# A change to a kernel

A Trainium2 kernel in Tile. Each change is traced through the code before it is run; then its result is given, and at the end why.

## The inputs

From the reference program:

~~~python
D_MODEL = 1024
BATCH = 1
SEQ = 1024
DEPTH = 1
DEC_BATCH = 8
DEC_SEQ = 1
PAST_LEN = 4096
PAGE_SIZE = 128
POOL_WINDOWS = (2, 4, 8, 16)
POOL_GROUPS = len(POOL_WINDOWS)
POOL_GROUP_WIDTH = 128
POOL_WIDTH = POOL_GROUPS * POOL_GROUP_WIDTH
POOL_BUF = max(POOL_WINDOWS) - 1
N_HEADS = 8
N_KV_HEADS = 2
HEAD_DIM = 64
GROUP = N_HEADS // N_KV_HEADS
Q_WIDTH = N_HEADS * HEAD_DIM
KV_WIDTH = N_KV_HEADS * HEAD_DIM
WINDOW = 128
BLOCK = WINDOW
D_FF = ((8 * D_MODEL + 3 * 256 - 1) // (3 * 256)) * 256
IN_WIDTH = POOL_WIDTH + Q_WIDTH + 2 * KV_WIDTH + 2 * D_MODEL
EPS = 1e-6
NEG = -1e30
kernel_name = "gated_pool_swa_hybrid_step"
_drawn_inputs = setup_inputs
def setup_inputs(seed: int = 0) -> dict:
    key = jax.random.key(seed)
    ks = jax.random.split(key, 20)
    w_buf = min(WINDOW, PAST_LEN)
    f32 = jnp.float32
    def nrm(k, shape, scale):
        return jax.random.normal(k, shape, f32) * scale
    return {
        "x_prompt": nrm(ks[0], (BATCH, SEQ, D_MODEL), 1.0),
        "x_sample": nrm(ks[1], (DEC_BATCH, DEC_SEQ, D_MODEL), 1.0),
        "cache_k": nrm(ks[2], (DEPTH, DEC_BATCH, w_buf, N_KV_HEADS, HEAD_DIM), 1.0),
        "cache_v": nrm(ks[3], (DEPTH, DEC_BATCH, w_buf, N_KV_HEADS, HEAD_DIM), 1.0),
        "state_pool": nrm(ks[4], (DEPTH, DEC_BATCH, POOL_BUF, POOL_WIDTH), 1.0),
        "norm1": 1.0 + nrm(ks[5], (DEPTH, D_MODEL), 0.05),
        "w_in": nrm(ks[6], (DEPTH, D_MODEL, IN_WIDTH), D_MODEL ** -0.5),
        "q_norm": 1.0 + nrm(ks[7], (DEPTH, HEAD_DIM), 0.05),
        "k_norm": 1.0 + nrm(ks[8], (DEPTH, HEAD_DIM), 0.05),
        "sinks": nrm(ks[9], (DEPTH, N_HEADS), 0.5),
        "pool_mix_w": nrm(ks[10], (DEPTH, POOL_GROUPS, POOL_GROUP_WIDTH, POOL_GROUP_WIDTH), POOL_GROUP_WIDTH ** -0.5),
        "pool_scale": 1.0 + nrm(ks[11], (DEPTH, POOL_WIDTH), 0.1),
        "w_pool_proj": nrm(ks[12], (DEPTH, POOL_WIDTH, D_MODEL), POOL_WIDTH ** -0.5),
        "w_attn_proj": nrm(ks[13], (DEPTH, Q_WIDTH, D_MODEL), Q_WIDTH ** -0.5),
        "w_out": nrm(ks[14], (DEPTH, D_MODEL, D_MODEL), D_MODEL ** -0.5),
        "norm2": 1.0 + nrm(ks[15], (DEPTH, D_MODEL), 0.05),
        "w_gate": nrm(ks[16], (DEPTH, D_MODEL, D_FF), D_MODEL ** -0.5),
        "w_up": nrm(ks[17], (DEPTH, D_MODEL, D_FF), D_MODEL ** -0.5),
        "w_down": nrm(ks[18], (DEPTH, D_FF, D_MODEL), D_FF ** -0.5),
    }
def setup_inputs(seed=0):
    import zlib
    import numpy as np
    out = dict(_drawn_inputs(seed))
    spreads = {}
    factors = {'q_norm': 8.0, 'sinks': 31.828}
    for name, (base, spread) in spreads.items():
        noise = np.random.default_rng([zlib.crc32(name.encode()), seed]).standard_normal(out[name].shape)
        drawn = base * np.exp(spread * noise) if base else spread * noise
        out[name] = __import__('jax').numpy.asarray(drawn.astype(out[name].dtype))
    for name, factor in factors.items():
        out[name] = (out[name] * factor).astype(out[name].dtype)
    return out
~~~

## The kernel

This version passes the check below. Parts that the changes do not touch are left out, as marked.

~~~python
from contextlib import ExitStack, contextmanager
import concourse.bass as bass
import concourse.tile as tile
from concourse import mybir
from concourse.masks import make_identity
F32 = mybir.dt.float32
F32R = mybir.dt.float32r
I32 = mybir.dt.int32
AF = mybir.ActivationFunctionType
ALU = mybir.AluOpType
AX = mybir.AxisListType
PSUM = bass.MemoryType.PSUM
DRAM = bass.MemoryType.DRAM
P = 128
NS = 8
SEQ = 1024
NT = NS + SEQ
KD = 8
D_FF = 2816
NF = D_FF // P
NEG = -1e30
EPS = 1e-6
CH = ((0, 264), (264, 384), (648, 384))
CB = ((0, 1), (2, 3, 4), (5, 6, 7))
_TC = dict(schedule_with_timeline_sim=True)
FILLS = (2, 2, 2) + (1,) * 12 + (2, 3, 7)
NFG = sum(FILLS) - 16
ORDER = (("g", 4), ("e", 0), ("g", 5), ("e", 1), ("g", 6), ("e", 2), ("b", 0), ("b", 1), ("e", 3), ("b", 2), ("b", 3),
         ("b", 4), ("b", 5), ("g", 7), ("b", 6), ("b", 7))
HALF = ((slice(0, 64), slice(64, 128)), (slice(64, 128), slice(0, 64)))
HT, NQ = NT // 2, NT // 4
def hybrid_step(tc, x_prompt, x_sample, cache_k, cache_v, state_pool, norm1, w_in, q_norm, k_norm, sinks,
# ... lines 33 to 36 left out
    V, A, G, T, SP = nc.vector, nc.scalar, nc.gpsimd, nc.tensor, nc.sync
    def pool(name, bufs=1, side="left", **kw):
        es = ExitStack()
        p = es.enter_context(tc.tile_pool(name=name, bufs=bufs, side=side, reuse_waits="tile", **kw))
        return p, es
    def psum_pool(name, bufs):
        es = ExitStack()
        p = es.enter_context(tc.tile_pool(name=name, bufs=bufs, space=PSUM, reuse_waits="tile"))
        return p, es
    const, const_es = pool("const")
    wp, wp_es = pool("wp")
    tmp, tmp_es = pool("tmp", bufs=4)
    scr, scr_es = pool("scr", space=DRAM)
    def t516(name):
        return tmp.tile([P, HT], F32, tag="t512", name=name)
    def t512(name):
        return t516(name)[:, :512]
    warm = const.tile([P, 1], F32, name="warm")
    V.memset(warm, 1.0)
    A.activation(warm, warm, AF.Square)
    ident = const.tile([P, P], F32, name="ident")
    make_identity(nc, ident)
    ones = const.tile([P, P], F32, name="ones")
    G.memset(ones, 1.0)
    bones = const.tile([P, P], F32, name="bones")
# ... lines 62 to 64 left out
    mask = const.tile([P, 384], F32, name="mask")
    G.memset(mask, 0.0)
    G.affine_select(out=mask, in_=mask, pattern=[[1, 384]], base=0, channel_multiplier=-1,
                    compare_op=ALU.is_ge, fill=NEG)
    G.affine_select(out=mask, in_=mask, pattern=[[-1, 384]], base=128, channel_multiplier=1,
                    compare_op=ALU.is_ge, fill=NEG)
    icnt = const.tile([P, 16], F32, name="icnt")
    for i in range(16):
        G.memset(icnt[:, i:i + 1], 1.0 / (i + 1))
    bm64 = const.tile([64, 8], F32, name="bm64")
    G.memset(bm64, 1.0)
    G.affine_select(out=bm64, in_=bm64, pattern=[[-8, 8]], base=0, channel_multiplier=1,
                    compare_op=ALU.is_ge, fill=0.0)
    G.affine_select(out=bm64, in_=bm64, pattern=[[8, 8]], base=7, channel_multiplier=-1,
                    compare_op=ALU.is_ge, fill=0.0)
    sinkb = const.tile([P, 8], F32, name="sinkb")
    knb = const.tile([P, 64], F32, name="knb")
    sink64 = const.tile([64, 1], F32, name="sink64")
    def late_vectors():
        SP.dma_start(sinkb, sinks.broadcast_to([P, 8]))
        SP.dma_start(knb, k_norm.broadcast_to([P, 64]))
        for b in range(8):
            SP.dma_start(sink64[8 * b:8 * b + 8, :], sinks.rearrange("o h -> h o"))
    cols = const.tile([P, 22], F32, name="cols")
# ... lines 89 to 92 left out
    qn8 = const.tile([P, 1], F32, name="qn8")
    rq = const.tile([P, 8, 2, 4], F32, name="rq")
    ssq = const.tile([P, 8, 2, 4], F32, name="ssq")
    qks = const.tile([P, 5, NS], F32, name="qks")
    vst = const.tile([NS, P], F32, name="vst")
    def rsqrt(y, v, n, parts, e):
        a = const.tile([P, 40], F32, tag="rs_a", bufs=2, name="rs_a")[:parts, :n]
        e.tensor_scalar(y.bitcast(I32), v.bitcast(I32), -0.5, 1597463007.0, op0=ALU.mult, op1=ALU.add)
        for _ in range(3):
            e.tensor_mul(a, y, y)
            if e is V:
                V.scalar_tensor_tensor(a, a, -0.5, v, ALU.mult, ALU.mult)
                V.scalar_tensor_tensor(y, a, 1.5, y, ALU.add, ALU.mult)
            else:
                e.tensor_mul(a, a, v)
                e.tensor_scalar(a, a, -0.5, 1.5, op0=ALU.mult, op1=ALU.add)
                e.tensor_mul(y, y, a)
    def rstd_of(ss, n, inv, name, parts=P, e=G):
        v = const.tile([P, 40], F32, tag="rs_v", bufs=2, name="rs_v")[:parts, :n]
        y = const.tile([P, 40], F32, tag="rs_y", bufs=3, name=name)[:parts, :n]
        V.tensor_scalar(v, ss, inv, EPS, op0=ALU.mult, op1=ALU.add)
        rsqrt(y, v, n, parts, e)
        return y
    def wsplit(raw, nk, e=V, p=None, bufs=4):
        hi = (p or wp).tile([P, 4, P], F32R, tag="whi", bufs=bufs, name="whi")[:, :nk]
        lo = (p or wp).tile([P, 4, P], F32R, tag="wlo", bufs=bufs, name="wlo")[:, :nk]
        A.copy(hi, raw)
        e.tensor_sub(lo, raw, hi.bitcast(F32))
        return hi, lo
    def wraw(nk=4):
        return wp.tile([P, 4, P], F32, tag="wraw", bufs=3, name="wraw")[:, :nk]
    def wload(view, k0, k1, c0, e=V):
        us = []
        for k in range(k0, k1, 4):
            n = min(4, k1 - k)
            raw = wraw(n)
            SP.dma_start(raw, view[:, k:k + n, c0:c0 + P])
            us.append((n,) + wsplit(raw, n, e))
        return [(hi[:, i], lo[:, i]) for n, hi, lo in us for i in range(n)]
    def wload_q(j, e=V, p=None, bufs=4):
        us = []
        for k in range(0, 8, 4):
            raw = wraw()
            for half in range(2):
                c0 = 512 + 64 * (j + 4 * half)
                SP.dma_start(raw[:, :, 64 * half:64 * half + 64], win_v[:, k:k + 4, c0:c0 + 64])
            us.append(wsplit(raw, 4, e, p, bufs))
        return [(hi[:, i], lo[:, i]) for hi, lo in us for i in range(4)]
    def wload_q01():
        raws = []
        for half in range(2):
            raw = unit(u1, "qw")[:, :1024].rearrange("p (k c) -> p k c", k=8)
            SP.dma_start(raw, win_v[:, :, 512 + 256 * half:640 + 256 * half])
            raws.append(raw)
        return raws
    def wsplit_q01(raws, j, e=V):
        hi, lo = (unit(u1, x, F32R)[:, :1024].rearrange("p (k c) -> p k c", k=8) for x in ("qwh", "qwl"))
        for half in range(2):
            c = slice(64 * half, 64 * half + 64)
            A.copy(hi[:, :, c], raws[half][:, :, 64 * j:64 * j + 64])
            e.tensor_sub(lo[:, :, c], raws[half][:, :, 64 * j:64 * j + 64], hi[:, :, c].bitcast(F32))
        return [(hi[:, i], lo[:, i]) for i in range(8)]
    def wload_raw(view, c0):
        raw = unit(u1, "wr")[:, :1024].rearrange("p (k c) -> p k c", k=8)
        for k in (0, 4):
            SP.dma_start(raw[:, k:k + 4], view[:, k:k + 4, c0:c0 + P])
        return raw
    def wsplit2(raw, e=V):
        r = []
        for k in (0, 4):
            hi, lo = wsplit(raw[:, k:k + 4], 4, e)
            r += [(hi[:, i], lo[:, i]) for i in range(4)]
        return r
    def wload_attn(c0):
        raw = wraw()
        for half in range(2):
            SP.dma_start(raw[64 * half:64 * half + 64], wap_v[half][:, :, c0:c0 + P])
        hi, lo = wsplit(raw, 4)
        return [(hi[:, i], lo[:, i]) for i in range(4)]
    def mm(ps, ws, rhs):
        n = len(ws)
        for k, (wh, wl) in enumerate(ws):
            xh, xl = rhs(k)
            T.matmul(ps, lhsT=wh, rhs=xh, start=(k == 0), stop=False)
            T.matmul(ps, lhsT=wh, rhs=xl, start=False, stop=False)
            T.matmul(ps, lhsT=wl, rhs=xh, start=False, stop=(k == n - 1))
    def split(hi, lo, src, e=V):
        A.copy(hi, src)
        e.tensor_sub(lo, src, hi.bitcast(F32))
# ... lines 182 to 185 left out
    wg_v = w_gate[0].rearrange("(k p) c -> p k c", p=P)
    wu_v = w_up[0].rearrange("(k p) c -> p k c", p=P)
    wd_v = w_down[0].rearrange("(f p) c -> p f c", p=P)
    xscr = scr.tile([P, KD, NT], F32, name="xscr")
    def shift_caches():
        G.dma_start(new_k_sample[0][:, 0:127], cache_k[0][:, 1:128])
        G.dma_start(new_v_sample[0][:, 0:127], cache_v[0][:, 1:128])
        G.dma_start(new_pool_sample[0][:, 0:14], state_pool[0][:, 1:15])
    pend = []
    def defer(fn, n=1):
        pend.append([n, fn])
    def tick():
        for e in list(pend):
            e[0] -= 1
            if e[0] <= 0:
                pend.remove(e)
                e[1]()
    def flush():
        while pend:
            tick()
    u1, u1_es = pool("u1", bufs=28)
    def unit(p, name, dt=F32):
        return p.tile([P, NT], dt, tag="u", name=name)
    ps1, ps1_es = psum_pool("ps1", 8)
    def bank(name):
        return ps1.tile([P, 512], F32, tag="ps", name=name)
    hTh = [unit(u1, f"hTh{k}", F32R) for k in range(KD)]
    hTl = [unit(u1, f"hTl{k}", F32R) for k in range(KD)]
    QA, QB = [], []
# ... lines 215 to 221 left out
    VV = kvp.tile([P, 8, 4, 64], F32R, name="VV")
# ... lines 223 to 225 left out
        srcs = [(norm1, 0, 8), (norm2, 8, 8), (pool_scale, 16, 4)]
        for src, r, n in srcs:
            if r0 <= r < r1:
                SP.dma_start(rows[r - r0:r - r0 + n, :P], src.rearrange("o (r c) -> (o r) c", c=P))
        for half in range(2):
# ... lines 231 to 233 left out
        def rest():
            pc = bank("pc")
            T.transpose(pc[:, :r1 - r0], rows[:r1 - r0, :P], ident[:r1 - r0, :r1 - r0])
            V.tensor_copy(cols[:, r0:r1], pc[:, :r1 - r0])
            if r1 > 20:
                V.tensor_scalar(qn8, cols[:, 20:21], 0.125, None, op0=ALU.mult)
        return rest
    def norm_load(c):
        tiles = []
        if c == 0:
            xt = st.tile([NS, 1024], F32, name="xs")
# ... lines 245 to 253 left out
    def norm_stats(c, tiles, on_act):
        nt = len(tiles)
        ss = const.tile([P, 4], F32, tag="ss", bufs=2, name="ss")
        if c == 0:
            V.memset(ss, 1.0)
        for i, (n, off, xt) in enumerate(tiles):
            junk = st.tile([P, 1024], F32, tag="junk", bufs=2, name="junk")
# ... lines 261 to 268 left out
    def behind(*key):
        a, v = turned[key]
        with tc.issue_after(a.ins), tc.issue_after(v.ins):
            yield
    def turn(c, tiles, k):
# ... lines 274 to 280 left out
        def keep(e=A):
            xT = st.tile([P, 384], F32, tag="xT", bufs=8, name="xT")[:, :N]
            if e is A:
                A.copy(xT, pt[:, :N])
            else:
                V.tensor_copy(xT, pt[:, :N])
            SP.dma_start(xscr[:, k, c0:c0 + N], xT)
        return keep
    def spread_of(c, rstd, pb):
        N, nb, o = CH[c][1], len(CB[c]), (NS if c == 0 else 0)
        dg = t512("dg")
        if o:
            V.tensor_scalar(dg[:, :o], ident[:, :o], rstd[:, 0:1], None, op0=ALU.mult)
        V.tensor_mul(dg[:, o:N].rearrange("p (b t) -> p b t", t=P), ident.unsqueeze(1).broadcast_to([P, nb, P]),
                     rstd[:, (1 if o else 0):].unsqueeze(2).broadcast_to([P, nb, P]))
        T.matmul(pb[:, :N], lhsT=ones, rhs=dg[:, :N], start=True, stop=True)
    def norm_bc(c, rstd):
        c0, N = CH[c]
        pb = bank("pb")
        spread_of(c, rstd, pb)
        A.copy(bc1[:, c0:c0 + N], pb[:, :N])
    def bc_of(c):
        return bc1[:, CH[c][0]:CH[c][0] + CH[c][1]]
    def rhs_of(hi, lo, c):
        c0, N = CH[c]
        return lambda k: (hi[k][:, c0:c0 + N], lo[k][:, c0:c0 + N])
    def group(ws, hi, lo, c, ps):
        ps = ps[:, :CH[c][1]]
        mm(ps, ws, rhs_of(hi, lo, c))
        return ps
    def do_k(ws, c):
        N, nb, o = CH[c][1], len(CB[c]), (NS if c == 0 else 0)
        b0 = CB[c][0]
        ps = group(ws, hTh, hTl, c, bank("pk"))
        def rest():
# ... lines 316 to 319 left out
            def token_major():
# ... lines 321 to 325 left out
                ss = const.tile([P, 8], F32, tag="kss", bufs=2, name="kss")[:, :2 * nb]
# ... lines 327 to 337 left out
                def back():
                    pt2 = bank("pk2")[:, :nb * P]
                    for i in range(nb):
                        T.transpose(pt2[:, i * P:(i + 1) * P], kt[:, i * P:(i + 1) * P], ident)
                    sl = slice(b0 * P, (b0 + nb) * P)
                    for kv, (d, e) in enumerate(HALF):
                        A.activation(Kh[kv][d, sl], pt2[d], AF.Copy, scale=knc[d])
                        V.scalar_tensor_tensor(Kl[d, sl], pt2[d], knc[d], Kh[kv][d, sl].bitcast(F32),
                                               ALU.mult, ALU.subtract)
                        G.tensor_copy(Kh[kv][e, sl], Kh[kv][d, sl])
# ... lines 348 to 351 left out
    def do_v(ws, c):
        N, nb, o = CH[c][1], len(CB[c]), (NS if c == 0 else 0)
        b0 = CB[c][0]
        ps = group(ws, hTh, hTl, c, bank("pv"))
# ... lines 356 to 375 left out
        return rest
    def do_q(ws, c, j, bank, last=False):
        c0, N = CH[c]
        nb, o, b0 = len(CB[c]), (NS if c == 0 else 0), CB[c][0]
# ... lines 380 to 382 left out
        ps = group(ws, hTh, hTl, c, bank("pq"))
# ... lines 384 to 395 left out
            def stats():
                pt = bank("pqt")[:, :nb * P]
                for i in range(nb):
                    T.transpose(pt[:, i * P:(i + 1) * P], sq[:, o + i * P:o + (i + 1) * P], ident)
                V.reduce_sum(ssq[:, b0:b0 + nb, :, j], pt.rearrange("p (b g d) -> p b g d", g=2, d=64), axis=AX.X)
                if last:
                    r = rstd_of(ssq[:, b0:b0 + nb].rearrange("p b g j -> p (b g j)"), nb * 8, 1.0 / 64, "rstdq")
                    V.tensor_copy(rq[:, b0:b0 + nb].rearrange("p b g j -> p (b g j)"), r)
# ... lines 404 to 414 left out
    keep = []
# ... lines 416 to 483 left out
    at, at_es = pool("at", bufs=2, side="right")
    ps2, ps2_es = psum_pool("ps2", 1)
    u = [unit(u1, f"uu{g}") for g in range(4)]
    def ptile(tag, name):
        return ps2.tile([P, 512], F32, tag=tag, bufs=2, name=name)
# ... lines 489 to 491 left out
    def att_scores(b, kv):
        q0 = NS + P * b
        d = HALF[kv][0]
        k0 = P * max(b - 1, 0)
        mk = mask[:, 0:256] if b else mask[:, 128:384]
        a = Att()
        a.pr = pr = at.tile([P, 4, 256], F32, tag="p", bufs=3, name="pr")
        mx = at.tile([P, 4], F32, tag="mx", bufs=3, name="mx")
        nm = at.tile([P, 4], F32, tag="nm", bufs=3, name="nm")
        dn = at.tile([P, 4], F32, tag="dn", bufs=3, name="dn")
        es = at.tile([P, 4], F32, tag="es", bufs=3, name="es")
        q_all = (QA, QB)[kv]
        kh = Kh[kv][:, k0:k0 + 256]
# ... lines 505 to 532 left out
    def att_transpose(b, kv, a):
        a.ph, a.pl = {}, {}
        for hf in range(min(b + 1, 2)):
            pt = ptile("t", "pt")
            for j in range(4):
                T.transpose(pt[:, P * j:P * j + P], a.pr[:, j, P * hf:P * hf + P], ident)
            a.ph[hf] = at.tile([P, 512], F32R, tag="ph", bufs=3, name="ph")
            a.pl[hf] = at.tile([P, 512], F32R, tag="pl", bufs=3, name="pl")
            split(a.ph[hf], a.pl[hf], pt)
# ... lines 542 to 548 left out
        py = ptile("y", "py")
# ... lines 550 to 561 left out
    sums = const.tile([P, 4, 8], F32, name="sums")
    def pool_state():
        sm = t512("sps")
        SP.dma_start(sm[:120], state_pool[0].rearrange("b t c -> (b t) c"))
        pt = ptile("t", "pts")
        for g in range(4):
            T.transpose(pt[:, 120 * g:120 * g + 120], sm[:120, P * g:P * g + P], ident[:120, :120])
        stT = pt[:, 0:480].rearrange("p (g b t) -> p g b t", g=4, b=8)
        for g in range(4):
            V.reduce_sum(sums[:, g], stT[:, g, :, 16 - (2 << g):15], axis=AX.X)
    def u_group(g, c):
        c0, N = CH[c]
        if c == 0:
            wu_[0] = wload(win_v, 0, 8, P * g)
        ps = group(wu_[0], hTh, hTl, c, ptile("mm", "pu"))
        V.tensor_mul(u[g][:, c0:c0 + N], ps, bc_of(c))
        tick()
    wu_ = [None]
    def pool_means(g):
# ... lines 581 to 591 left out
        src = ug[:, NS:NT]
# ... lines 593 to 600 left out
        hd = const.tile([P, 16], F32, tag="hd", bufs=2, name="hd")[:, :w]
# ... lines 602 to 610 left out
    def sample_attention():
        sm = at.tile([P, 40], F32, tag="sm", bufs=1, name="sqs")
# ... lines 613 to 654 left out
        mx = at.tile([64, 4], F32, tag="smx", bufs=1, name="smx")
# ... lines 656 to 663 left out
        z = at.tile([64, 8], F32, tag="sz", bufs=1, name="sz")
# ... lines 665 to 693 left out
    if True:
        wqs[3] = wload_q(3)
        bank_q[0] = bq = lambda name: ptile("mm" if name == "pq" else "t", name)
        do_q(wqs[3], 0, 3, bq, True)()
        def q_fill(j, c, load, last=False):
            if load:
                wqs[j] = wload_q(j)
            do_q(wqs[j], c, j, bq, last)()
        fill = [lambda a=a: q_fill(*a) for a in ((3, 1, False), (2, 1, False, True),
                                                 (2, 2, False), (3, 2, True, True))]
        fill += [lambda g=g, c=c: u_group(g, c) for g in range(4) for c in range(3)]
        wg = [None]
        def gate_fill(m, c):
            if c == 0:
                wg[0] = wload(win_v, 0, 8, 2304 + P * m)
                if m > 1:
                    tm.append(unit(kp, f"t{m}"))
            ps = group(wg[0], hTh, hTl, c, ptile("mm", "pg0"))
            V.tensor_mul(tm[m][:, CH[c][0]:CH[c][0] + CH[c][1]], ps, bc_of(c))
            tick()
        fill += [lambda m=m, c=c: gate_fill(m, c) for m in range(8) for c in range(3)][:NFG]
        flush()
        pool_state()
        sample = sample_attention()
        units = [(b, kv) for b in range(8) for kv in range(2)]
        live = {}
        for i, nf in enumerate(FILLS):
            if i < 16:
                live[i] = att_scores(*units[i])
            for _ in range(nf):
                fill.pop(0)()
            if not nf:
                tick()
            if 0 <= i - 1 < 16:
# ... lines 728 to 732 left out
        for _ in sample:
# ... lines 734 to 737 left out
    kvp_es.close()
    u2, u2_es = pool("u2", bufs=7, side="right")
    ps3, ps3_es = psum_pool("ps3", 8)
    def bank3(name):
        return ps3.tile([P, 512], F32, tag="p2" if name == "po" else "ps", bufs=2 if name == "po" else 6, name=name)
    with tc.issue_after(live[15].ins.ins):
        shift_caches()
    Eh, El = [], []
    raw = wraw()
    SP.dma_start(raw, pool_mix_w[0].rearrange("g c d -> c g d"))
    mh, ml = wsplit(raw, 4)
    def mix(g):
        for c in range(3):
            c0, N = CH[c]
            ps = bank3("pm")[:, :N]
            mm(ps, [(mh[:, g], ml[:, g])], lambda k: (Eh[g][:, c0:c0 + N], El[g][:, c0:c0 + N]))
            A.activation(Eh[g][:, c0:c0 + N], ps, AF.Copy, scale=psc[g])
            V.scalar_tensor_tensor(El[g][:, c0:c0 + N], ps, psc[g], Eh[g][:, c0:c0 + N].bitcast(F32),
                                   ALU.mult, ALU.subtract)
    def gate(col0, m, out, ws=None, c_from=0):
        ws = ws or wload(win_v, 0, 8, col0 + P * m)
        for c in range(c_from, 3):
            c0, N = CH[c]
            ps = group(ws, hTh, hTl, c, bank3("pg"))
            V.tensor_mul(out[:, c0:c0 + N], ps, bc_of(c))
            A.activation(out[:, c0:c0 + N], out[:, c0:c0 + N], AF.Sigmoid)
            tick()
# ... lines 765 to 768 left out
    def attn_gate(m):
        if m == len(tm):
            tm.append(unit(kp if m < 5 else u2 if m < 6 else u1, f"t{m}"))
        gate(2304, m, tm[m], wg[0] if m * 3 < NFG else None, max(NFG - m * 3, 0))
    def attn_proj(m):
        ws = wload_attn(P * m)
        for c in range(3):
            c0, N = CH[c]
            ps = group(ws, QA, QB, c, bank3("pa"))
            V.tensor_mul(tm[m][:, c0:c0 + N], ps, tm[m][:, c0:c0 + N])
            tick()
    for what, m in ORDER:
        if what == "e":
            with tc.issue_after(live[15].yv.ins):
                pool_means(m)
        elif what == "g":
            attn_gate(m)
        elif what == "b":
            attn_proj(m)
    wscr = [scr.tile([P, 2, 4, P], F32, name=f"w{i}") for i in range(14)]
    def first_pair():
        for o, view in ((0, wg_v), (7, wu_v)):
            def load(kh, m):
                w = wraw()
                SP.dma_start(w, view[:, 4 * kh:4 * kh + 4, P * m:P * m + P])
                return w
            def keep(i, w):
                for a, part in enumerate(wsplit(w, 4)):
                    SP.dma_start(wscr[o + i][:, a], part.bitcast(F32))
            w = load(0, 0)
            keep(0, w)
            yield
            b12 = load(0, 1)
            V.tensor_sub(w, b12, w)
            keep(4, w)
            yield
            b22 = load(1, 1)
            keep(6, b22)
            yield
            V.tensor_sub(b12, b22, b12)
            keep(3, b12)
            yield
            V.tensor_sub(w, b22, w)
            keep(1, w)
            yield
            b21 = load(1, 0)
            keep(2, b21)
            yield
            V.tensor_sub(w, b21, w)
            keep(5, w)
            yield
    pre = first_pair()
    sg = []
    for m in range(8):
        sg.append(unit(u1, f"sg{m}"))
        gate(1280, m, sg[m])
        for _ in range(2):
# ... lines 826 to 829 left out
    for m in range(8):
        ws = wload(wpp_v, 0, 4, P * m)
        Mh.append(unit(u1, "mh", F32R))
        Ml.append(unit(u1, "ml", F32R))
        for c in range(3):
            c0, N = CH[c]
# ... lines 836 to 844 left out
    def dbank(name):
        return pd.tile([P, 2, 512], F32, tag="d", name=name)
    x2scr = scr.tile([P, KD, 2, 2, NQ], F32, name="x2scr")
    sscr = [[scr.tile([P, 2, 2, NQ], F32, name=f"s{i}_{kp}") for kp in range(6)] for i in range(7)]
    mw, mw_es = pool("mw", side="right")
    xb, xb_es = pool("xb", side="right")
    xa, xa_es = pool("xa", side="right")
    def quarter(t, s):
        return slice(HT * t + NQ * s, HT * t + NQ * s + NQ)
    XG, acc = [], []
    for s, p in enumerate((xa, xb)):
        XG.append(p.tile([P, 2, KD, NQ], F32, name=f"xg{s}"))
        acc.append(p.tile([P, 2, NQ], F32, name=f"acc{s}"))
    def wide(name):
        return mw.tile([P, 1024], F32, tag="raw", bufs=4, name=name)
    def out_proj(s, m):
# ... lines 861 to 863 left out
        SP.dma_start(x2, xs)
        ps = dbank("pw")
        for t in range(2):
            mm(ps[:, t, :NQ], ws, lambda k: (Mh[k][:, quarter(t, s)], Ml[k][:, quarter(t, s)]))
        V.tensor_add(x2, ps[:, :, :NQ], x2)
        SP.dma_start(x2scr[:, m, :, s], x2)
        if m == 0:
# ... lines 871 to 880 left out
    NG = 86
    def norm_scale(s):
        pst = dbank("pst")
        parts = [x.rearrange("p t c -> p (t c)") for x in (acc[s], last[s])]
        for i in range(6):
            for n, a in enumerate(parts):
                T.matmul(pst[:NG, 0, 2 * i:2 * i + 2], lhsT=a[:, NG * i:NG * i + NG], rhs=ones[:, 0:2],
                         start=(n == 0), stop=(n == 1))
        rstd = rstd_of(pst[:NG, 0, 0:12:2], 6, 1.0 / 1024, "rstd2", parts=NG, e=V)
        dg = t516("dg2")[:NG].rearrange("p (i c) -> p i c", i=6)
        V.tensor_mul(dg, ident[:NG, :NG].unsqueeze(1).broadcast_to([NG, 6, NG]),
                     rstd.unsqueeze(2).broadcast_to([NG, 6, NG]))
        yield
        pb = dbank("pb3")
        for t in range(2):
            T.matmul(pb[:, t, :NQ], lhsT=ones[:NG], rhs=dg[:, 3 * t:3 * t + 3].rearrange("p i c -> p (i c)"),
                     start=True, stop=True)
        for kh, t in ((0, 0), (1, 0), (0, 1), (1, 1)):
            x = XG[s][:, t, 4 * kh:4 * kh + 4]
            V.tensor_mul(x, x, pb[:, t, :NQ].unsqueeze(1).broadcast_to([P, 4, NQ]))
        yield
    def combos(s, out):
        B = lambda t, kh: XG[s][:, t, 4 * kh:4 * kh + 4].rearrange("p k c -> p (k c)")
        a11, a12, a21, a22 = B(0, 0), B(0, 1), B(1, 0), B(1, 1)
        def parts(i, src):
            hi, lo = unit(u1, f"c{i}h", F32R), unit(u1, f"c{i}l", F32R)
            split(hi, lo, src)
            out[i] = [x.rearrange("p (k c) -> p k c", k=4) for x in (hi, lo)]
        s1, s2 = unit(u1, "s1"), unit(u1, "s2")
        V.tensor_add(s1, a21, a22)
        parts(1, a11)
        yield
        V.tensor_sub(s2, s1, a11)
        parts(2, a12)
        yield
        V.tensor_sub(a21, a11, a21)
        parts(6, s2)
        yield
        V.tensor_sub(a12, a12, s2)
        parts(7, a21)
        yield
        parts(5, s1)
        yield
        parts(4, a22)
        yield
        parts(3, a12)
        yield
    def chain(*gens):
        for g in gens:
            yield from g
# ... lines 931 to 936 left out
        for _ in range((1, 0, 1, 1, 2, 2, 1, 1)[m]):
# ... lines 938 to 940 left out
    mt = [m0]
    def half(name):
        return mt[0].tile([P, 2, NQ], F32, tag="h", name=name)
    nth = [0]
    def wparts(src):
        if nth[0] is None:
            return wsplit(src, 4)
        nth[0] += 1
        return wsplit(src, 4) if nth[0] % 5 else wsplit(src, 4, p=mw, bufs=1)
    def wtemp(name):
        return wp.tile([P, 4, P], F32, tag="wraw", bufs=3, name=name)
    def wblocks(view, c0):
        r = []
        for kh in range(2):
            raw = wide("raw").rearrange("p (k m c) -> p k m c", k=4, m=2)
            SP.dma_start(raw.rearrange("p k m c -> p k (m c)"), view[:, 4 * kh:4 * kh + 4, c0:c0 + 2 * P])
            r += [raw[:, :, 0], raw[:, :, 1]]
        b11, b12, b21, b22 = r
        t1, t2, t3 = (wtemp(x) for x in ("t1", "t2", "t3"))
        V.tensor_sub(t1, b12, b11)
        V.tensor_sub(t2, b22, t1)
        yield wparts(b11)
        yield wparts(t2)
        yield wparts(b21)
        V.tensor_sub(t3, b22, b12)
        yield wparts(t3)
        yield wparts(t1)
        V.tensor_sub(t2, b21, t2)
        yield wparts(t2)
        yield wparts(b22)
    def triple(ps, wh, wl, ah, al, start, stop):
        T.matmul(ps, lhsT=wh, rhs=ah, start=start, stop=False, skip_group_check=True)
        T.matmul(ps, lhsT=wh, rhs=al, start=False, stop=False, skip_group_check=True)
        T.matmul(ps, lhsT=wl, rhs=ah, start=False, stop=stop, skip_group_check=True)
    def strassen(ws, streams, out):
        sl = slice(streams[0], streams[-1] + 1)
        def bank(name):
            return dbank(name)[:, sl, :NQ]
        def prod(i, ps, start, stop):
            wh, wl = next(ws)
            for n, s in enumerate(streams):
                ah, al = hc[s][i]
                for k in range(4):
                    triple(ps[:, n], wh[:, k], wl[:, k], ah[:, k], al[:, k], start and k == 0, stop and k == 3)
        x = bank("px")
        prod(1, x, True, True)
        s1, t16, t167 = out.temps()
        s1, t16, t167 = s1[:, sl], t16[:, sl], t167[:, sl]
        A.copy(s1, x)
        yield
        y = bank("py")
        prod(6, y, True, True)
        V.tensor_add(t16, y, s1)
        yield
        prod(2, x, False, True)
        out.block(0, 0, x, None, sl)
        yield
        prod(7, y, False, True)
        V.tensor_add(t167, y, s1)
        yield
        z = bank("pz")
        prod(5, z, True, True)
        out.block(1, 1, z, t167, sl)
        yield
        prod(4, y, False, True)
        out.block(1, 0, y, s1, sl)
        yield
        prod(3, z, False, True)
        out.block(0, 1, z, t16, sl)
        yield
    class Gate:
        def __init__(self):
            self.g11 = half("g11")
            self.t = None
        def temps(self):
            if self.t is None:
                self.t = [half(x) for x in ("g21", "g12", "g22")]
                self.g = {(0, 0): self.g11, (1, 0): self.t[0], (0, 1): self.t[1], (1, 1): self.t[2]}
            return self.t
        def block(self, t, m, ps, add, sl):
            g = self.g[t, m][:, sl]
            if add is None:
                A.activation(g, ps, AF.Silu)
            else:
                V.tensor_add(g, ps, add)
                A.activation(g, g, AF.Silu)
    class Up:
        def __init__(self, gate):
            self.gate = gate
        def temps(self):
            return [half(x) for x in ("us1", "ut16", "ut167")]
        def block(self, t, m, ps, add, sl):
            g = self.gate.g[t, m][:, sl]
            if add is None:
                V.tensor_mul(g, ps, g)
            else:
                V.tensor_add(add, ps, add)
                V.tensor_mul(g, add, g)
    def save(p, g, sl):
        def put(i, a):
            SP.dma_start(sscr[i - 1][p // 2][:, p % 2, sl], a[:, sl])
        def comb(op, o, a, b):
            op(o[:, sl], a[:, sl], b[:, sl])
        a11, a12, a21, a22 = g[0, 0], g[0, 1], g[1, 0], g[1, 1]
        put(1, a11)
        s1, s2, s4 = half("fs1"), half("fs2"), half("fs4")
        comb(V.tensor_add, s1, a21, a22)
        put(4, a22)
        put(5, s1)
        comb(V.tensor_sub, s2, s1, a11)
        put(6, s2)
        comb(V.tensor_sub, a21, a11, a21)
        put(7, a21)
        put(2, a12)
        comb(V.tensor_sub, s4, a12, s2)
        put(3, s4)
    norm = chain(norm_scale(1), combos(1, hc[1]))
    def kept(o, in_units):
        for i in range(7):
            if in_units:
                u = unit(u1, "wk", F32R)
                SP.dma_start(u[:, :1024].bitcast(F32), wscr[o + i].rearrange("p a k c -> p (a k c)"))
                u = u[:, :1024].rearrange("p (a k c) -> p a k c", a=2, k=4)
                yield u[:, 0], u[:, 1]
            else:
                r = [wp.tile([P, 4, P], F32R, tag=t, bufs=4, name=t) for t in ("whi", "wlo")]
                for a in range(2):
                    SP.dma_start(r[a].bitcast(F32), wscr[o + i][:, a])
                yield r
    for n, (p, streams) in enumerate([(0, [0])] + [(p, [0, 1]) for p in range(1, 11)] + [(0, [1])]):
        g = Gate()
        u_ = Up(g)
        for i, _ in enumerate(chain(strassen(wblocks(wg_v, 2 * P * p) if p else kept(0, n), streams, g),
                                    strassen(wblocks(wu_v, 2 * P * p) if p else kept(7, n), streams, u_))):
            if n == 0 and i in (1, 4, 5, 6, 7, 8, 9, 10, 11):
                next(norm)
        if n == 0:
            for _ in norm:
                pass
        save(p, g.g, slice(streams[0], streams[-1] + 1))
        if n == 1:
            m0_es.close()
            xb_es.close()
            m1, m1_es = pool("m1", bufs=16, side="right")
            mt[0] = m1
    KPS = (1, 2, 3, 4, 5, 0)
    KKS = [kk for kp in KPS for kk in (2 * kp, 2 * kp + 1) if kk < 11]
    TAIL = KKS[-3:]
    def srcs(i, r):
        for kp in KPS:
            n = 2 if kp < 5 else 1
            raw = unit(u1, "ar")
            SP.dma_start(raw[:, :HT * n], sscr[i - 1][kp][:, :n].rearrange("p k s c -> p (k s c)"))
            hi, lo = unit(u1, "ah", F32R), unit(u1, "al", F32R)
            split(hi[:, :HT * n], lo[:, :HT * n], raw[:, :HT * n])
            for k in range(n):
                r[2 * kp + k] = [x[:, HT * k:HT * k + HT].rearrange("p (s c) -> p s c", s=2) for x in (hi, lo)]
            yield
    def wd_row(f, m, dst):
        SP.dma_start(dst.rearrange("p j c -> p (j c)"), wd_v[:, f, 512 * m:512 * m + 512])
        return dst
    def dtemp(name):
        return Y["w"].tile([P, 4, P], F32, tag="wd", bufs=4, name=name)
    H1, H2 = {}, {}
    def keep(h, kk):
        if kk % 2 == 0:
            u = unit(u1, "H")[:, :1024].rearrange("p (k j c) -> p k j c", k=2, j=4)
            h[kk], h[kk + 1], h["pair", kk] = u[:, 0], u[:, 1], u
        return h[kk]
    def operand(i, kk):
        k0, k1 = 2 * kk, 2 * kk + 1
        if i == 1:
            return wd_row(k0, 0, keep(H1, kk))
        if i == 2:
            return wd_row(k1, 0, dtemp("d21"))
        if i == 6:
            w = wd_row(k0, 1, dtemp("d12"))
            h2 = wd_row(k1, 1, keep(H2, kk))
            V.tensor_sub(h2, h2, w)
            V.tensor_add(H1[kk], H1[kk], h2)
            return H1[kk]
        if i == 7:
            return H2[kk]
        if i == 4:
            w = wd_row(k1, 0, dtemp("d21"))
            V.tensor_sub(w, w, H1[kk])
            return w
        if i == 5:
            w = dtemp("t1")
            wd_row(k1, 1, H2[kk])
            V.tensor_sub(w, H2[kk], H1[kk])
            return w
    def down(i, ps, start, stop, mid=None):
        r = {}
        a = srcs(i, r)
        def one(j, kk, w):
            for s in range(2):
                triple(ps[j][:, s, :NQ], w[0][:, j], w[1][:, j], r[kk][0][:, s], r[kk][1][:, s],
                       start and kk == KKS[0], stop and kk == KKS[-1])
        tail = {}
        for kk in KKS:
            if kk not in r:
                next(a)
            w = wparts(operand(i, kk))
            if kk in TAIL:
                tail[kk] = w
            else:
                for j in range(4):
                    one(j, kk, w)
            if mid and kk == KKS[5]:
                mid()
        for j in range(4):
            for kk in TAIL:
                one(j, kk, tail[kk])
    def residual(t, m):
        r = []
        for j in range(4):
            y = half(f"y{t}{m}")
            SP.dma_start(y, x2scr[:, 4 * m + j, t])
            r.append(y)
        return r
    def store(f, t, y):
        y = y.rearrange("p s c -> p (s c)")
        po = dbank("po")
        small, n = (slice(0, NS), NS) if t == 0 else (slice(0, 4), 4)
        cs = [NS, NS + P, NS + 2 * P, HT - P] if t == 0 else [4 + P * b for b in range(4)]
        for b, c in enumerate(cs):
            T.transpose(po[:, 0, P * b:P * b + P], y[:, c:c + P], ident)
        T.transpose(po[:n, 1, 0:P], y[:, small], ident)
        ob, o2 = t512("ob3"), t512("ys")
        A.copy(ob, po[:, 0])
        V.tensor_copy(o2[:n, :P], po[:n, 1, 0:P])
        cols_ = slice(P * f, P * f + P)
        if t == 0:
            SP.dma_start(y_sample[:, 0, cols_], o2[:NS, :P])
            SP.dma_start(y_prompt[0, 0:3 * P, cols_].rearrange("(b p) c -> p b c", p=P),
                         ob[:, :3 * P].rearrange("p (b c) -> p b c", c=P))
            SP.dma_start(y_prompt[0, 3 * P:508, cols_], ob[4:, 3 * P:])
        else:
            SP.dma_start(y_prompt[0, 508:512, cols_], o2[:4, :P])
            SP.dma_start(y_prompt[0, 512:1024, cols_].rearrange("(b p) c -> p b c", p=P),
                         ob.rearrange("p (b c) -> p b c", c=P))
    J = range(4)
    Y = {}
    x = [dbank("dx") for _ in J]
    def residuals():
        m1_es.close()
        mw_es.close()
        md, es = pool("md", bufs=18, side="right")
        mt[0] = md
        Y["w"] = md
        for t, m in ((0, 1), (1, 1), (1, 0), (0, 0)):
            Y[t, m] = residual(t, m)
        Y["es"] = es
    nth[0] = None
    down(1, x, True, True, residuals)
    y12, y22, y21, y11 = Y[0, 1], Y[1, 1], Y[1, 0], Y[0, 0]
    for j in J:
        s1 = half("ds1")
        A.copy(s1, x[j][:, :, :NQ])
        for y in (y12, y22, y21):
            G.tensor_add(y[j], y[j], s1)
    down(2, x, False, True)
    for j in J:
        V.tensor_add(y11[j], x[j][:, :, :NQ], y11[j])
    y = [dbank("dy") for _ in J]
    down(6, y, True, True)
    for j in J:
        V.tensor_add(y12[j], y[j][:, :, :NQ], y12[j])
    down(7, y, False, True)
    for j in J:
        V.tensor_add(y22[j], y[j][:, :, :NQ], y22[j])
    down(4, y, False, True)
    for j in J:
        V.tensor_add(y21[j], y[j][:, :, :NQ], y21[j])
    z = [dbank("dz") for _ in J]
    down(5, z, True, True)
    for j in J:
        V.tensor_add(y22[j], z[j][:, :, :NQ], y22[j])
    a = {}
    for _ in srcs(3, a):
        pass
    def full(j):
        return [(4 * m + j, t, yy[j]) for t, m, yy in ((0, 0, y11), (1, 0, y21), (1, 1, y22))]
    def part(j):
        return [(4 + j, 0, y12[j])]
    todo = full(0) + full(1) + part(0) + full(2) + part(1) + full(3) + part(2)
    for j in J:
        for kg in range(3):
            n = min(4, 11 - 4 * kg)
            wh, wl = (wp.tile([P, 4, P], F32R, tag=t, bufs=4, name=t) for t in ("whi", "wlo"))
            for q in range(0, n, 2):
                k = min(2, n - q)
                kk = 4 * kg + q
                src = H2["pair", kk][:, :k, j]
                split(wh[:, q:q + k], wl[:, q:q + k], src)
            for k in range(n):
                kk = 4 * kg + k
                ah, al = a[kk]
                for s in range(2):
                    triple(z[j][:, s, :NQ], wh[:, k], wl[:, k], ah[:, s], al[:, s], False, kk == 10)
                if j and kk % 2:
                    store(*todo.pop(0))
        V.tensor_add(y12[j], z[j][:, :, :NQ], y12[j])
    store(*part(3)[0])
    flush()
    for e in (Y["es"], pd_es, u1_es, scr_es, tmp_es, wp_es, const_es):
        e.close()
_INS = ["x_prompt", "x_sample", "cache_k", "cache_v", "state_pool", "norm1", "w_in", "q_norm", "k_norm", "sinks",
        "pool_mix_w", "pool_scale", "w_pool_proj", "w_attn_proj", "w_out", "norm2", "w_gate", "w_up", "w_down"]
_OUTS = [(1, 1024, 1024), (8, 1, 1024), (1, 1, 128, 2, 64), (1, 1, 128, 2, 64), (1, 1, 15, 512),
         (1, 8, 128, 2, 64), (1, 8, 128, 2, 64), (1, 8, 15, 512)]
def kernel(**inputs):
    import numpy as _np
    import concourse.bacc as _bacc
    from concourse.bass_utils import run_bass_kernel_spmd as _run
    nc = _bacc.Bacc("TRN2", target_bir_lowering=False, num_devices=1)
    arrays, args = {}, []
    for name in _INS:
        a = _np.ascontiguousarray(inputs[name])
        arrays[f"in_{name}_dram"] = a
        args.append(nc.dram_tensor(f"in_{name}_dram", a.shape, mybir.dt.from_np(a.dtype), kind="ExternalInput").ap())
    for i, shape in enumerate(_OUTS):
        args.append(nc.dram_tensor(f"out_{i}_dram", shape, F32, kind="ExternalOutput").ap())
    with tile.TileContext(nc, schedule_with_timeline_sim=True) as tc:
        hybrid_step(tc, *args)
    r = _run(nc, [arrays], core_ids=[0])
    return tuple(r.results[0][f"out_{i}_dram"] for i in range(len(_OUTS)))
~~~

## The check

Each version is built for the chip and then run in the instruction-level simulator with its race detector on. The run must end, and the outputs must be finite and agree with the reference within bounds. A version can fail by a data race, a semaphore race, a deadlock, NaN or inf, wrong values, a read of memory that it has not written, or a refusal by the build. The simulator fills memory that was never written with NaN and refuses most reads of bytes that still belong to an earlier tile. Tile gives a tile its slot at its first write; tiles of one tag take their slots in the order in which the code first writes them, while other ready work may be reordered; a deadlock over slots is found when the kernel is built. The race detector takes semaphore waits and drains, with what follows from them, as order. Queue order serves between TensorE's matmuls and transposes, except in the row-tile case below; on another engine it does not order a compute instruction's write after an earlier compute instruction's read, whatever the distance. It also counts as data races, when nothing orders them, two engines on one PSUM bank and 32-partition quadrant, reads included; two matmuls from different row tiles of one tiling mode into one bank and quadrant; and two Pool instructions in which different Q7 cores both read or both write the same 16 partitions, the cores being counted from each operand's start partition. A wait on an engine's compute instruction covers its earlier compute instructions. Most reads of SBUF or PSUM bytes last written under another tensor's name are refused, padding included.

## Change 1, to the kernel above

~~~diff
--- before.py
+++ after.py
@@ -785,16 +785,20 @@
             attn_gate(m)
         elif what == "b":
             attn_proj(m)
-    wscr = [scr.tile([P, 2, 4, P], F32, name=f"w{i}") for i in range(14)]
+    wscr = [scr.tile([P, 2, 4, P], F32, name=f"w{i}") for i in range(7)]
+    tscr = {i: scr.tile([P, 4, P], F32, name=f"t{i}") for i in (1, 3, 4, 5)}
     def first_pair():
-        for o, view in ((0, wg_v), (7, wu_v)):
+        for up, view in enumerate((wg_v, wu_v)):
             def load(kh, m):
                 w = wraw()
                 SP.dma_start(w, view[:, 4 * kh:4 * kh + 4, P * m:P * m + P])
                 return w
             def keep(i, w):
-                for a, part in enumerate(wsplit(w, 4)):
-                    SP.dma_start(wscr[o + i][:, a], part.bitcast(F32))
+                if not up:
+                    for a, part in enumerate(wsplit(w, 4)):
+                        SP.dma_start(wscr[i][:, a], part.bitcast(F32))
+                elif i in tscr:
+                    SP.dma_start(tscr[i], w)
             w = load(0, 0)
             keep(0, w)
             yield
@@ -1055,23 +1059,28 @@
         comb(V.tensor_sub, s4, a12, s2)
         put(3, s4)
     norm = chain(norm_scale(1), combos(1, hc[1]))
-    def kept(o, in_units):
+    def kept_gate(early):
         for i in range(7):
-            if in_units:
+            if i < early:
+                r = [wp.tile([P, 4, P], F32R, tag=t, bufs=4, name=t) for t in ("whi", "wlo")]
+                for a in range(2):
+                    SP.dma_start(r[a].bitcast(F32), wscr[i][:, a])
+                yield r
+            else:
                 u = unit(u1, "wk", F32R)
-                SP.dma_start(u[:, :1024].bitcast(F32), wscr[o + i].rearrange("p a k c -> p (a k c)"))
+                SP.dma_start(u[:, :1024].bitcast(F32), wscr[i].rearrange("p a k c -> p (a k c)"))
                 u = u[:, :1024].rearrange("p (a k c) -> p a k c", a=2, k=4)
                 yield u[:, 0], u[:, 1]
-            else:
-                r = [wp.tile([P, 4, P], F32R, tag=t, bufs=4, name=t) for t in ("whi", "wlo")]
-                for a in range(2):
-                    SP.dma_start(r[a].bitcast(F32), wscr[o + i][:, a])
-                yield r
+    def kept_up():
+        for i, (kh, m) in enumerate(((0, 0), (0, 0), (1, 0), (0, 0), (0, 0), (0, 0), (1, 1))):
+            raw = unit(u1, "wk")[:, :512].rearrange("p (k c) -> p k c", k=4)
+            SP.dma_start(raw, tscr[i] if i in tscr else wu_v[:, 4 * kh:4 * kh + 4, P * m:P * m + P])
+            yield wparts(raw)
     for n, (p, streams) in enumerate([(0, [0])] + [(p, [0, 1]) for p in range(1, 11)] + [(0, [1])]):
         g = Gate()
         u_ = Up(g)
-        for i, _ in enumerate(chain(strassen(wblocks(wg_v, 2 * P * p) if p else kept(0, n), streams, g),
-                                    strassen(wblocks(wu_v, 2 * P * p) if p else kept(7, n), streams, u_))):
+        for i, _ in enumerate(chain(strassen(wblocks(wg_v, 2 * P * p) if p else kept_gate(0 if n else 4), streams, g),
+                                    strassen(wblocks(wu_v, 2 * P * p) if p else kept_up(), streams, u_))):
             if n == 0 and i in (1, 4, 5, 6, 7, 8, 9, 10, 11):
                 next(norm)
         if n == 0:
@@ -1109,27 +1118,29 @@
         return h[kk]
     def operand(i, kk):
         k0, k1 = 2 * kk, 2 * kk + 1
+        h1 = keep(H1, kk) if i == 1 else H1[kk]
         if i == 1:
-            return wd_row(k0, 0, keep(H1, kk))
+            return wd_row(k0, 0, h1)
         if i == 2:
             return wd_row(k1, 0, dtemp("d21"))
+        if i == 5:
+            w = wd_row(k0, 1, dtemp("d12"))
+            V.tensor_sub(h1, w, h1)
+            return h1
+        if i == 3:
+            return wd_row(k1, 1, keep(H2, kk))
         if i == 6:
-            w = wd_row(k0, 1, dtemp("d12"))
-            h2 = wd_row(k1, 1, keep(H2, kk))
-            V.tensor_sub(h2, h2, w)
-            V.tensor_add(H1[kk], H1[kk], h2)
-            return H1[kk]
+            V.tensor_sub(h1, H2[kk], h1)
+            return h1
         if i == 7:
             return H2[kk]
-        if i == 4:
-            w = wd_row(k1, 0, dtemp("d21"))
-            V.tensor_sub(w, w, H1[kk])
-            return w
-        if i == 5:
-            w = dtemp("t1")
-            wd_row(k1, 1, H2[kk])
-            V.tensor_sub(w, H2[kk], H1[kk])
-            return w
+    def ahead(i, kk):
+        if i == 6:
+            w = wd_row(2 * kk, 0, dtemp("d11"))
+            V.tensor_sub(H2[kk], H1[kk], w)
+        elif i == 7:
+            w = wd_row(2 * kk + 1, 0, dtemp("d21"))
+            V.tensor_sub(H1[kk], w, H1[kk])
     def down(i, ps, start, stop, mid=None):
         r = {}
         a = srcs(i, r)
@@ -1142,6 +1153,7 @@
             if kk not in r:
                 next(a)
             w = wparts(operand(i, kk))
+            ahead(i, kk)
             if kk in TAIL:
                 tail[kk] = w
             else:
@@ -1182,66 +1194,61 @@
                          ob.rearrange("p (b c) -> p b c", c=P))
     J = range(4)
     Y = {}
-    x = [dbank("dx") for _ in J]
-    def residuals():
+    def open_d():
         m1_es.close()
         mw_es.close()
-        md, es = pool("md", bufs=18, side="right")
-        mt[0] = md
-        Y["w"] = md
-        for t, m in ((0, 1), (1, 1), (1, 0), (0, 0)):
-            Y[t, m] = residual(t, m)
-        Y["es"] = es
+        md, Y["es"] = pool("md", bufs=20, side="right")
+        mt[0] = Y["w"] = md
+    def add(out, ps, b):
+        for j in J:
+            V.tensor_add(out[j], ps[j][:, :, :NQ], b[j])
+    def block(t, m):
+        Y[t, m] = residual(t, m)
+        for j in J:
+            V.tensor_add(Y[t, m][j], Y[t, m][j], s1[j])
     nth[0] = None
-    down(1, x, True, True, residuals)
-    y12, y22, y21, y11 = Y[0, 1], Y[1, 1], Y[1, 0], Y[0, 0]
+    x = [dbank("dx") for _ in J]
+    down(1, x, True, True, open_d)
+    s1 = [half("ds1") for _ in J]
     for j in J:
-        s1 = half("ds1")
-        A.copy(s1, x[j][:, :, :NQ])
-        for y in (y12, y22, y21):
-            G.tensor_add(y[j], y[j], s1)
-    down(2, x, False, True)
-    for j in J:
-        V.tensor_add(y11[j], x[j][:, :, :NQ], y11[j])
+        A.copy(s1[j], x[j][:, :, :NQ])
+    Y[0, 0] = residual(0, 0)
+    down(2, x, False, True, lambda: block(1, 1))
+    add(Y[0, 0], x, Y[0, 0])
+    z = [dbank("dz") for _ in J]
+    down(5, z, True, True, lambda: block(0, 1))
+    add(Y[1, 1], z, Y[1, 1])
+    down(3, z, False, True)
+    add(Y[0, 1], z, Y[0, 1])
     y = [dbank("dy") for _ in J]
-    down(6, y, True, True)
-    for j in J:
-        V.tensor_add(y12[j], y[j][:, :, :NQ], y12[j])
+    down(6, y, True, True, lambda: block(1, 0))
+    add(Y[0, 1], y, Y[0, 1])
     down(7, y, False, True)
-    for j in J:
-        V.tensor_add(y22[j], y[j][:, :, :NQ], y22[j])
-    down(4, y, False, True)
-    for j in J:
-        V.tensor_add(y21[j], y[j][:, :, :NQ], y21[j])
-    z = [dbank("dz") for _ in J]
-    down(5, z, True, True)
-    for j in J:
-        V.tensor_add(y22[j], z[j][:, :, :NQ], y22[j])
+    add(Y[1, 1], y, Y[1, 1])
     a = {}
-    for _ in srcs(3, a):
+    for _ in srcs(4, a):
         pass
-    def full(j):
-        return [(4 * m + j, t, yy[j]) for t, m, yy in ((0, 0, y11), (1, 0, y21), (1, 1, y22))]
+    def done(j):
+        return [(4 * m + j, t, Y[t, m][j]) for t, m in ((0, 0), (0, 1), (1, 1))]
     def part(j):
-        return [(4 + j, 0, y12[j])]
-    todo = full(0) + full(1) + part(0) + full(2) + part(1) + full(3) + part(2)
+        return [(j, 1, Y[1, 0][j])]
+    todo = done(0) + done(1) + part(0) + done(2) + part(1) + done(3) + part(2)
     for j in J:
         for kg in range(3):
             n = min(4, 11 - 4 * kg)
             wh, wl = (wp.tile([P, 4, P], F32R, tag=t, bufs=4, name=t) for t in ("whi", "wlo"))
             for q in range(0, n, 2):
                 k = min(2, n - q)
-                kk = 4 * kg + q
-                src = H2["pair", kk][:, :k, j]
+                src = H1["pair", 4 * kg + q][:, :k, j]
                 split(wh[:, q:q + k], wl[:, q:q + k], src)
             for k in range(n):
                 kk = 4 * kg + k
                 ah, al = a[kk]
                 for s in range(2):
-                    triple(z[j][:, s, :NQ], wh[:, k], wl[:, k], ah[:, s], al[:, s], False, kk == 10)
+                    triple(y[j][:, s, :NQ], wh[:, k], wl[:, k], ah[:, s], al[:, s], False, kk == 10)
                 if j and kk % 2:
                     store(*todo.pop(0))
-        V.tensor_add(y12[j], z[j][:, :, :NQ], y12[j])
+        V.tensor_add(Y[1, 0][j], y[j][:, :, :NQ], Y[1, 0][j])
     store(*part(3)[0])
     flush()
     for e in (Y["es"], pd_es, u1_es, scr_es, tmp_es, wp_es, const_es):
~~~

### Trace

1. Hunks in order.
- `wscr` shrinks from 14 to 7 DRAM tiles. `tscr` adds four `[P, 4, P]` DRAM tiles for i in (1, 3, 4, 5). `first_pair` writes split parts for the gate matrix and raw differences for the up matrix.
- `kept` becomes `kept_gate(early)`, which uses wp tags `whi`/`wlo` for i < early and u1 units otherwise. `kept_up()` uses one u1 unit plus `wparts` per item.
- `operand` is reworked and `ahead` is added: H1, H2 and md tag `wd`.
- The down section runs products 1, 2, 5, 3, 6, 7, 4. Pool md has `bufs=20`, and PSUM groups go x, z, y.

2. `first_pair`, up pass. The strassen consumer wants b11, t2, b21, t3, t1, t4, b22 at positions 0 to 6. `keep(4)` receives b12−b11 (t1), `keep(3)` b22−b12 (t3), `keep(1)` b22−t1 (t2) and `keep(5)` b21−t2 (t4). These are the four keys of `tscr`. `kept_up` takes positions 0, 2 and 6 from `wu_v` at (0,0), (1,0) and (1,1), that is b11, b21 and b22. Every `tscr` entry is written before it is read, and the overwrite of `w` after its DMA is a tile dependency that Tile tracks. The values are right.

3. Down algebra by hand. H1 = B11 at i=1. At i=5 `V.tensor_sub(h1, w, h1)` gives B12−B11 = T1. At i=3 H2 = B22. At i=6 H1 = B22−T1 = T2, and `ahead` makes H2 = T2−B11 = B22−B12 = T3, used at i=7. `ahead(7)` makes H1 = B21−T2 = T4, which the last loop reads through `H1["pair", ...]` with `srcs(4)`. For kk=2 `keep` creates the pair unit, kk=3 takes its other half, and kk=10 creates a pair that is half used. Every name is written before its first read.

4. Sums. x = M1, then M1+M2 into Y[0,0]. z = M5 into Y[1,1], then M5+M3 into Y[0,1]. y = M6 into Y[0,1], M6+M7 into Y[1,1], and finally M6+M7+M4 into Y[1,0]. Each of Y[1,1], Y[0,1] and Y[1,0] receives M1 from `block`. All four Winograd blocks come out. The stores number 5 per j for j = 1, 2, 3, so 15, against 3·4 + 3 = 15 entries in `todo`. `part(2)` is popped at j=3, after its add.

5. md slots. Tag `h` holds four `ds1` and sixteen residual tiles, 20 in all, with `bufs=20`. `half` is first called after `open_d` has set `mt[0]`. No `h` tile has to wait for a slot.

6. Does the u1 pool have slots for the new `wk` units during n == 0? The pool is `pool("u1", bufs=28)`, and `unit` uses the single tag `u`. Each `combos` run creates `c{i}h` and `c{i}l` for i = 1 to 7, which is 14 units, plus `s1` and `s2` for a while. `hc[0]` is read by every pass with streams `[0, 1]`, n = 1 to 10. `hc[1]` is read until n = 11. The driver of `combos(0, ...)` is partly left out, but n = 0 reads all seven entries of `hc[0][i]` and n = 1 to 10 read them again, so its 14 units stay live.

7. Slot count through n = 0. `next(norm)` runs at i = 1, 4, 5, ..., 11. `norm_scale` takes the calls at i = 1 and 4, and `combos(1, ...)` takes seven, at 5 to 11. Gate items 4, 5 and 6 use units at steps 4, 5 and 6.
- After i=5: 14 + s1, s2 + 2 = 18.
- After i=6: 20.
- After i=7: parts(6) gives 22.
- After i=8: s2 is done, parts(7) gives 23.
- After i=9: parts(5) gives 25, and s1 is then done, so 24.
- After i=10: 26.
- After i=11: parts(3) gives 28.

The `wk` unit of step 11 (up item 4) is the 27th. It frees once `wsplit` has read it, so `c3h` and `c3l` can still take their slots.

8. Step 12 is up item 5: `raw = unit(u1, "wk")...`, then `SP.dma_start(raw, tscr[i] ...)`. All 28 slots now belong to `hc[0]` and `hc[1]`. The earliest that one returns is after the last matmul on a stream-0 operand, in n = 10. Step 13 (item 6) needs a unit as well. The replaced `kept(7, 0)` took `whi`/`wlo` from wp here and asked for no unit.

9. Can n = 10 run without item 5, so that this is only a delay? `wparts(raw)` in item 5 is the sixth call (`nth[0]` = 6, and 6 % 5 is not 0), so it writes wp's `whi` and `wlo`. Tiles of one tag are first written in code order, so the `whi` and `wlo` tiles of n = 1 to 10 in wp stand behind item 5's. Item 5's `A.copy(hi, raw)` needs the DMA into `wk`, the DMA needs a slot of `u`, the slot needs n = 10's matmuls, and those need weights behind item 5. The chain closes on itself.

10. Could item 5's unit be taken before `c3h` and `c3l`? Both are written in code at i = 11, before step 12 asks for its unit, and tag order fixes that. Nor is an `hc` tile dead early: passes 1 to 10 call `prod` for all of 1 to 7 on both streams. At n = 11 the problem is absent, because stream 0's 14 units have been released by then.

11. Weighing. The algebra, DRAM names, store count and md slots hold. The cycle in steps 8 and 9 depends only on printed lines: 28 slots, 28 long-lived `hc` units and a 29th request ahead of their last readers. It holds under every schedule and is met while the kernel is being built, before any value could go wrong. The forecast is a slot deadlock on tag `u` of u1, at the sixth `kept_up` item of the first pass.

Verdict before the run: it deadlocks (chance of passing: 5 in 100).

### Result

The version deadlocked.

~~~text
DeadlockException: Deadlock detected!
Tile raw_7611 (needed by I-7612, InstDMACopy from kernel.py::960) is waiting for a slot of tag 'raw' (without tag= or offset=, a tile's tag is its name) of pool 'mw' (bufs=4); all of that tag's slots are held by raw_7145, raw_7147, raw_7368, raw_7370.
Tile t1_7372 (needed by I-7375, InstTensorTensor from kernel.py::964) is waiting for a slot of tag 'wraw' of pool 'wp' (bufs=3); all of that tag's slots are held by t1_7149, t2_7150, t3_7151.
Tile wk_7089 (needed by I-7090, InstDMACopy from kernel.py::1077) is waiting for a slot of tag 'u' of pool 'u1' (bufs=28); all of that tag's slots are held by c1h_6484, c1h_6940, c1l_6485, c1l_6941, c2h_6558, c2h_6961, c2l_6559, c2l_6962, c3h_6786, c3h_7085, c3l_6787, c3l_7086, c4h_6714, c4h_7060, c4l_6715, c4l_7061, c5h_6641, c5h_7037, c5l_6642, c5l_7038, c6h_6563, c6h_6989, c6l_6564, c6l_6990, c7h_6637, c7h_7014, c7l_6638, c7l_7015.
Tile whi_7377 (needed by I-7379, InstTensorCopy from kernel.py::119) is waiting for a slot of tag 'whi' (without tag= or offset=, a tile's tag is its name) of pool 'mw' (bufs=1); all of that tag's slots are held by whi_7216.
If the tiles on a line above must be live at the same time, raise bufs= for their tag or give some of them another tag.
  line 1272, in kernel: with tile.TileContext(nc, schedule_with_timeline_sim=True) as tc:
~~~

## Trying a fix

Steps 8 and 9 found it: `wk_7089`, from `kept_up`, waits for tag `u` of `u1`, whose 28 slots are the listed `c1h` to `c7l` pairs of both streams. The raw up block needs a short-lived slot elsewhere: `wraw()`, of identical shape, in `wp`.

~~~diff
--- before.py
+++ after.py
@@ -1074,5 +1074,5 @@
     def kept_up():
         for i, (kh, m) in enumerate(((0, 0), (0, 0), (1, 0), (0, 0), (0, 0), (0, 0), (1, 1))):
-            raw = unit(u1, "wk")[:, :512].rearrange("p (k c) -> p k c", k=4)
+            raw = wraw()
             SP.dma_start(raw, tscr[i] if i in tscr else wu_v[:, 4 * kh:4 * kh + 4, P * m:P * m + P])
             yield wparts(raw)
~~~

`wraw` has three slots, and each raw tile frees after its split, before the `t1` to `t3` tiles of pass 1 are first written. Tag `u` then peaks at exactly 28, with the gate's `wk` units gone by then. No space is added. The down section, never reached, is the risk: `md` needs about 49 KiB per partition in decimal thousands, against about 53 freed, and its algebra and slot order recount correctly. Chance of passing: 88 in 100.

The patched version passed the check.

The run confirms the patch; it was not run on a chip. It cures the cycle but gives up the raw up blocks' unit slots everywhere, though trouble began at item 5 of the first pass. "about 49 KiB" should be 49,472 bytes, about 48.3 KiB, unpadded. "each raw tile frees" before `t1` to `t3` overstates it: `t1` can be written while the raws of items 5 and 6 are held.

## Why change 1 failed

The rule, stated in the check, is that tiles of one tag are first written in code order. A request must therefore not wait for a slot whose last readers need tiles that, in the order of their own tag, stand behind a tile whose first write waits for that request. Before the change, `kept(7, 0)` loaded ready split parts straight into `whi` and `wlo` of `wp`, so the up weights of the first pass asked for no unit.

On a chip. The build stops while the instructions are being ordered, so no program exists and nothing reaches a chip.

The trace in hindsight. Steps 8 and 9 decided it, and they hold. A recount of step 7 gives 17, 20, 22, 23, 24, 26 and 28 units after i = 5 to 11. The 18 that it gives after i=5 is one too many: `s2` is first written at i = 6, and a tile takes its slot at its first write. The later counts stand.

Step 5 is false as worded: "`half` is first called after `open_d`". `Gate.__init__` already calls `half("g11")` in the first pass. It holds only within the down section, where 4 + 16 = 20 `h` tiles fit `bufs=20`.

Step 11 says that the cycle "depends only on printed lines", yet step 6 had left open the driver of `combos` for stream 0, which is partly left out. The holders in the message settle that stream 0's 14 units are live. The down algebra of steps 3 and 4 is unchanged in the patched version, which passed.

To carry over. When a temporary is moved into a pool whose long-lived tiles are created in the same interleaved loop, count that tag's live tiles trip by trip up to the last request. Then check whether the slot's release depends on tiles queued behind that request.
